# A change to a kernel

A Trainium2 kernel in raw Bass. Each change is traced through the code before it is run; then its result is given, and at the end why.

## The inputs

From the reference program:

~~~python
D_MODEL = 1024
BATCH = 1
SEQ = 512
DEPTH = 1
N_META = 16
EPS = 1e-6
ATT_HEADS = 8
ATT_HEAD_DIM = 64
ATT_WIDTH = ATT_HEADS * ATT_HEAD_DIM
Q_BLOCK = 128
HGRN_HEADS = 8
HGRN_K = 128
HGRN_V = 128
HGRN_KEY_WIDTH = HGRN_HEADS * HGRN_K
HGRN_WIDTH = HGRN_HEADS * HGRN_V
HGRN_CHUNK = 64
N_GROUPS = 4
EXPERTS_PER_GROUP = 8
N_EXPERTS = N_GROUPS * EXPERTS_PER_GROUP
TOP_K = 2
EXPERT_FF = 512
MOE_BLOCK = 128
IN_SIZES = (ATT_WIDTH, ATT_WIDTH, ATT_WIDTH, ATT_HEADS, HGRN_KEY_WIDTH, HGRN_KEY_WIDTH, HGRN_WIDTH, HGRN_WIDTH, D_MODEL, D_MODEL)
IN_WIDTH = sum(IN_SIZES)
D_FF = 2816
FOURIER_GROUPS = 8
FOURIER_GROUP_DIM = 64
D_FOURIER = FOURIER_GROUPS * FOURIER_GROUP_DIM
D_SCONV = 512
SCONV_WIDTH = 3
DN_HEADS = 4
DN_HEAD_DIM = 128
D_DN = DN_HEADS * DN_HEAD_DIM
DN_CONV_WIDTH = 3
CHUNK = 64
N_BRANCH = 3
PROJ_SIZES = (D_FOURIER, 3 * D_SCONV, 3 * D_DN, D_DN, 2 * DN_HEADS, 2 * DN_HEADS, N_BRANCH * D_MODEL)
_drawn_inputs = setup_inputs
def setup_inputs(seed=0):
    out = dict(first_inputs(seed))
    for name, value in second_inputs(seed + 1).items():
        if name != "x":
            out[name + "_2"] = value
    return out
def setup_inputs(seed=0):
    import zlib
    import numpy as np
    out = dict(_drawn_inputs(seed))
    spreads = {}
    factors = {'hgrn_norm_w': 3.416, 'b_router_group': 6.093, 'b_router_expert': 4.662, 'dn_norm_2': 3.91}
    for name, (base, spread) in spreads.items():
        noise = np.random.default_rng([zlib.crc32(name.encode()), seed]).standard_normal(out[name].shape)
        drawn = base * np.exp(spread * noise) if base else spread * noise
        out[name] = jnp.asarray(drawn.astype(out[name].dtype))
    for name, factor in factors.items():
        out[name] = (out[name] * factor).astype(out[name].dtype)
    return out
~~~

## The kernel

This version passes the check below. Parts that the changes do not touch are left out, as marked.

~~~python
from contextlib import ExitStack
import numpy as np
import concourse.bass as bass
from concourse import mybir
F32 = mybir.dt.float32
F32R = mybir.dt.float32r
I32 = mybir.dt.int32
U32 = mybir.dt.uint32
ALU = mybir.AluOpType
ACT = mybir.ActivationFunctionType
AX = mybir.AxisListType.X
MUL, ADD, SUB, MAX = ALU.mult, ALU.add, ALU.subtract, ALU.max
D, NM, S, L = 1024, 16, 512, 528
# ... lines 14 to 34 left out
    at, n = {}, 0
    for name, w in widths.items():
        at[name] = n
# ... lines 38 to 86 left out
    def next(self):
        self.n += 1
        return self.sem
# ... lines 90 to 92 left out
    def at(self, n):
        return self.sem, self.base + n
    def last(self):
        return self.sem, self.base + self.n
class Signals:
    def __init__(self, nc):
        self.nc, self.idle, self.open, self.count = nc, {}, [], 0
    def take(self, engine, name):
        idle = self.idle.setdefault(engine, [])
        if idle:
            sem, base = idle.pop(0)
        else:
            self.count += 1
            sem, base = self.nc.alloc_semaphore(f"{engine}_{name}{self.count}"), 0
        s = Sig(sem, base, engine)
        self.open.append(s)
        return s
    def pe(self, name):
        return self.take("pe", name)
    def dve(self, name):
        return self.take("dve", name)
    def act(self, name):
        return self.take("act", name)
    def pool(self, name):
        return self.take("pool", name)
    def dma(self, name):
        return self.take("dma", name)
    def pdma(self, name):
        return self.take("pdma", name)
# ... lines 122 to 126 left out
class K:
    def __init__(self, nc, a, out):
        self.nc, self.a, self.out = nc, a, out
        self.P, self.V, self.A, self.G, self.SP = nc.tensor, nc.vector, nc.scalar, nc.gpsimd, nc.sync
        self.sig = Signals(nc)
        self.ps = nc.alloc_psum_tensor("ps", [128, 8, 512], F32).ap()
# ... lines 133 to 138 left out
        sb = self.sb
# ... lines 140 to 151 left out
    def sb(self, name, shape, dt=F32):
        return self.nc.alloc_sbuf_tensor(name, shape, dt).ap()
    def both(self, name, shape, st=None):
        at = -(-self.nc.sbuf_base // 32) * 32
        x = st.enter_context(self.nc.sbuf_tensor(name, shape, F32)).ap() if st else self.sb(name, shape)
        return x, self.nc.alloc_sbuf_tensor_at(name + "r", shape, F32R, offset=at).ap()
    def at(self, name, shape, offset, dt=F32):
        return self.nc.alloc_sbuf_tensor_at(name, shape, dt, offset=offset).ap()
# ... lines 160 to 162 left out
        return self.P.matmul(out, lhsT, rhs, start=start, stop=stop, skip_group_check=True)
    def tr(self, out, in_):
        n = in_.shape[0]
        return self.P.transpose(out, in_, self.ident[:n, :n])
# ... lines 167 to 172 left out
    def take(self, *banks):
        for value in dict.fromkeys(v for b in banks for v in self.until[b]):
            self.P.wait_ge(*value)
        for b in banks:
            self.until[b] = ()
    def give(self, banks, *values):
        for b in banks:
            self.until[b] = values
    def busy(self, b, n):
        self.take(b)
        for _ in range(n):
            self.mm(self.ps[:, b, 0:128], self.ones, self.ones, True, True)
    def pair(self, n=3):
        b = 2 * (self.turn % n)
        self.turn += 1
        self.take(b, b + 1)
# ... lines 189 to 295 left out
class Norm:
# ... lines 297 to 313 left out
    def sum_pe(self, m):
        k = self.k
        if m == 0:
            k.take(6, 7)
# ... lines 318 to 330 left out
    def gathered_pe(self, before=0, behind=0):
        k = self.k
        k.take(6, 7)
# ... lines 334 to 351 left out
        k.A.activation(rb, rb, ACT.Exp, scale=-0.5).then_inc(self.root.next(), 1)
# ... lines 353 to 365 left out
class Entry:
# ... lines 367 to 394 left out
    def sum_pe(self):
        k, b = self.k, 6 if self.r0 == 0 else 7
        banks = tuple(range(b, 8))
        k.take(*banks)
# ... lines 399 to 411 left out
        k.A.activation(rb, rb, ACT.Exp, scale=-0.5).then_inc(self.root.next(), 1)
class Split:
    def __init__(self, k, name):
        self.k, self.place, self.size, self.before = k, [], [], {}
# ... lines 416 to 428 left out
    def cast_act(self, i):
        if i < len(self.place):
            self.k.A.wait_ge(*self.k.there(self.place[i]))
            self.k.A.copy(self.halves(i)[0], self.part(i)).then_inc(self.cast.next(), 1)
# ... lines 433 to 442 left out
        self.before[i] = j
# ... lines 444 to 452 left out
class Parts:
    def __init__(self, k, name):
        self.k, self.high, self.low = k, k.sig.act("high" + name), k.sig.dve("low" + name)
    def high_act(self, src, h, *values, scale=1.0):
        after(self.k.A, *values)
        (self.k.A.copy(h, src) if scale == 1.0 else self.k.A.mul(h, src, scale)).then_inc(self.high.next(), 1)
# ... lines 459 to 505 left out
class Attention:
    TODO = [(p, j, q) for p in range(4) for j in range(2) for q in range(4)]
    def __init__(self, k, st, norm, parts, oaT):
        self.ahead = None
        self.k, self.norm, self.parts, self.oaT = k, norm, parts, oaT
        sb = lambda name, shape: st.enter_context(k.nc.sbuf_tensor(name, shape, F32)).ap()
# ... lines 512 to 514 left out
        self.prob, self.probT = sb("P", [128, 3, L]), sb("PT", [128, 3, 5, 128])
# ... lines 516 to 520 left out
        self.exp, self.turn_act, self.o_out = sig.act("exp"), sig.act("turn"), sig.act("o")
        self.gate_dve, self.ones_set, self.k_out = sig.dve("gate"), sig.dve("ones"), sig.dve("k")
        self.top, self.recip, self.prob_out, self.turn_dve = (sig.dve(n) for n in ("top", "recip", "prob", "turn"))
        self.vd, self.vd_out, self.vturn = k.sq[:, 1, :], sig.act("vd"), sig.pe("vturn")
# ... lines 525 to 528 left out
        self.bank = {}
# ... lines 530 to 536 left out
        k, P = self.k, self.k.P
# ... lines 538 to 555 left out
    def project_pe(self, p):
# ... lines 557 to 569 left out
        k.give((b, b + 1), self.vd_out.at(p + 1))
        self.bank["vturn", p] = b = k.pair()
        P = k.P
        P.wait_ge(*self.vd_out.at(p + 1))
        if p == 0:
            P.wait_ge(*k.ld_con.last())
        for m in range(4):
            k.tr(k.ps[:, b, 128 * m:128 * m + 128], self.vd[:, NM + 128 * m:NM + 128 * m + 128])
        k.tr(k.ps[0:NM, b + 1, 0:128], self.vd[:, 0:NM]).then_inc(self.vturn.next(), 1)
        k.give((b, b + 1), self.v_out.at(p + 1))
    def score_pe(self, n):
        k, P = self.k, self.k.P
# ... lines 582 to 594 left out
    def turn_pe(self, n):
        k, P = self.k, self.k.P
# ... lines 597 to 599 left out
        for m in range(q + 1):
            k.tr(k.ps[:, b, 128 * m:128 * m + 128], self.prob[:, u, NM + 128 * m:NM + 128 * m + 128])
        k.tr(k.ps[0:NM, b + 1, 0:128], self.prob[:, u, 0:NM]).then_inc(self.turned.next(), 1)
        k.give((b, b + 1), self.turn_dve.at(n + 1), self.turn_act.at(n + 1))
    def value_pe(self, n):
        k, P = self.k, self.k.P
# ... lines 606 to 608 left out
        P.wait_ge(*self.turn_act.at(n + 1))
        if n % 8 == 0:
            k.take(6)
# ... lines 612 to 618 left out
    def act(self):
        k, A = self.k, self.k.A
# ... lines 621 to 626 left out
        A.activation(f1, f1, ACT.Exp, scale=-1.0).then_inc(g.next(), 1)
        A.wait_ge(*g.last())
        A.activation(f1, f1, ACT.Ln, bias=1.0).then_inc(g.next(), 1)
        self.project_act(0)
        for n in range(len(self.TODO) + 2):
# ... lines 632 to 641 left out
            if 1 <= n <= len(self.TODO):
                m = n - 1
                A.wait_ge(*self.turned.at(m + 1))
                A.copy(self.probT[0:NM, m % 3, 0, :], k.ps[0:NM, self.bank["turn", m] + 1, 0:128]).then_inc(
                    self.turn_act.next(), 1)
            if n >= 2 and (n - 2) % 8 == 7:
                p = (n - 2) // 8
                A.wait_ge(*self.value.at(n - 1))
                A.copy(self.oaT[:, p, :], k.ps[:, 6, :]).then_inc(self.o_out.next(), 1)
    def score_view(self, b, q):
        return self.k.ps[:, b:b + 2, :].rearrange("p a c -> p (a c)")[:, 512 - NM - 128 * q:640]
    def project_act(self, p):
        k, A, i = self.k, self.k.A, p % 2
# ... lines 655 to 664 left out
        A.copy(two(self.vd), k.wide(self.bank["v", p])).then_inc(self.vd_out.next(), 1)
        b = self.bank["vturn", p]
        A.wait_ge(*self.vturn.at(p + 1))
        A.copy(self.va[:, i, 1:5, :].rearrange("p a c -> p (a c)"), k.ps[:, b, :])
        A.copy(self.va[0:NM, i, 0, :], k.ps[0:NM, b + 1, 0:128]).then_inc(self.v_out.next(), 1)
# ... lines 670 to 719 left out
        k, G = self.k, self.k.G
        G.wait_ge(*self.gate_dve.at(5))
        for p in range(4):
            if p >= 2:
                G.wait_ge(*self.value.at(8 * (p - 1)))
            G.dma_start(self.ka[64:65, p % 2], self.fx[2 * p:2 * p + 2, 2, :]).then_inc(self.c_row[p % 2].landing(), 16)
class Branch:
    def __init__(self, k, st, oaT):
        self.k, self.oaT = k, oaT
        self.gt = st.enter_context(k.nc.sbuf_tensor("gt", [128, 2, S], F32)).ap()
        sig = k.sig
        self.prod = sig.pe("bprod")
        self.sigm, self.mixed = sig.act("bsigm"), sig.dve("bmixed")
        self.part, self.chunk, self.bank = {}, {}, {}
    def load(self, W, m):
        k = self.k
        self.W = W
        self.part[m] = W.load(k.a["w_oa"][m, :, 0:1024])
        self.chunk[m] = k.loads
        k.load(k.a["w_oa"][m, :, 1024:1536], 512, self.prod.at(m + 1))
    def pe(self, m, pair):
        k, P = self.k, self.k.P
        wh, wl = self.W.halves_pe(self.part[m])
        self.bank["gate", m] = b = pair()
        for t in range(8):
            for p, (w, x) in enumerate(((wh, k.uh), (wh, k.ul), (wl, k.uh))):
                ins = k.mm(k.ps[:, b, :], w[t], x[:, t, NM:L], t == 0 and p == 0, t == 7 and p == 2)
            if t < 7:
                yield 1
        ins.then_inc(self.W.used.next(), 1)
        k.give((b, b + 1), self.sigm.at(m + 1))
        yield 1
        w = k.chunk(self.chunk[m])
        P.wait_ge(*k.there(self.chunk[m]))
        self.bank["prod", m] = b = pair()
        for t in range(4):
            ins = k.mm(k.ps[:, b, :], w[:, 128 * t:128 * t + 128], self.oaT[:, t, :], t == 0, t == 3)
            if t < 3:
                yield 1
        ins.then_inc(self.prod.next(), 1)
        k.give((b, b + 1), self.mixed.at(m + 1))
    def act(self, m):
        k, A, i = self.k, self.k.A, self.part[m]
        self.W.ahead_act(i)
        for _ in range(7):
            yield 1
        k.table(ACT.Tanh)
        A.wait_ge(*self.W.used.at(i + 1))
        A.activation(self.gt[:, m % 2, :], k.ps[:, self.bank["gate", m], :], ACT.Tanh,
                     scale=0.5).then_inc(self.sigm.next(), 1)
        for _ in range(4):
            yield 1
    def dve(self, m):
        k, V = self.k, self.k.V
        self.W.ahead_dve(self.part[m])
        for _ in range(11):
            yield 1
        V.wait_ge(*self.sigm.at(m + 1))
        V.wait_ge(*self.prod.at(m + 1))
        if m == 0:
            V.wait_ge(*k.spilled.last())
        V.scalar_tensor_tensor(out=k.hT[:, m, NM:L], in0=self.gt[:, m % 2, :], scalar=1.0,
                               in1=k.ps[:, self.bank["prod", m], :], op0=ADD, op1=MUL).then_inc(self.mixed.next(), 1)
class Fill:
    def __init__(self):
        self.rest = []
    def __call__(self, n):
        while n and self.rest:
            if next(self.rest[0], None) is None:
                self.rest.pop(0)
            n -= 1
def load_head(k, W, part, h):
    for n in "fqvg":
        x = "qfvg".index(n)
        part[n, h] = W.load(k.a["w_hg"][h, :, 1024 * x:1024 * x + 1024])
class Hgrn:
    def __init__(self, k, st, oh, branch, W, part, ahead):
        self.k, self.oh, self.branch, self.ahead = k, oh, branch, ahead
        sb = lambda name, shape: st.enter_context(k.nc.sbuf_tensor(name, shape, F32)).ap()
        self.q, self.g = sb("hq", [128, 2, S]), sb("hg", [128, 3, S])
# ... lines 800 to 806 stand in the diff
        sig = k.sig
        self.vd, self.vd_out, self.vturn = k.sq[:, 1, :], sig.act("hvd"), sig.pe("hvturn")
        self.lvl, self.diag = sig.pe("hlevel"), sig.pe("hdiag")
        self.kturn, self.kv, self.o_pe, self.sum = sig.pe("hkturn"), sig.pe("hkv"), sig.pe("ho"), sig.pe("hsum")
        self.lbe, self.q_out, self.f_sig, self.f_log = (sig.act(n) for n in ("hlb", "hq", "hfsig", "hflog"))
        self.v_out, self.g_sig, self.E_out, self.kd_exp = (sig.act(n) for n in ("hv", "hgsig", "hE", "hkdexp"))
        self.d_exp, self.kdt_out, self.o_sq, self.root = (sig.act(n) for n in ("hdexp", "hkdt", "hosq", "hroot"))
        self.lb, self.f_val, self.k_out = (sig.dve(n) for n in ("hlb", "hfval", "hk"))
        self.zero = sig.pool("hzero")
        self.b_out, self.qe_out, self.kd_sub, self.kd_out = (sig.dve(n) for n in ("hb", "hqe", "hkdsub", "hkd"))
        self.d_sub, self.K_out, self.Q_out = sig.dve("hdsub"), sig.dve("hK"), sig.dve("hQ")
        self.sc_out, self.dg_out, self.S_out, self.o_out = (sig.dve(n) for n in ("hsc", "hdg", "hS", "ho"))
        self.gn, self.fin, self.o_log = sig.dve("hgn"), sig.dve("hfin"), sig.act("holog")
        self.sigs = [self.fin, branch.mixed, branch.sigm, self.root]
        self.W, self.part = W, part
        self.bank = {}
        self.np = self.nr = 0
    def pair(self):
        b = 2 * (self.np % 2)
        self.np += 1
        self.k.take(b, b + 1)
        return b
    def row(self):
        b = 4 + self.nr % 2
        self.nr += 1
        self.k.take(b)
        return b
    def sp(self):
        k = self.k
        for h in range(10):
            if 0 < h < 8:
                load_head(k, self.W, self.part, h)
            for m in BESIDE[h]:
                self.branch.load(self.W, m)
    def pool(self):
        G = self.k.G
        G.memset(self.Kl, 0.0).then_inc(self.zero.next(), 1)
        G.memset(self.sc, 0.0).then_inc(self.zero.next(), 1)
    def pe(self):
        fill = Fill()
        for h in range(10):
            fill.rest += ([self.project_pe(h)] if h < 8 else []) + [self.branch.pe(m, self.pair) for m in BESIDE[h]]
            for n in range(8 if h else 0):
                if h < 9:
                    self.level_pe(h - 1, n)
                fill(STEPS[h][0])
                if h >= 2:
                    self.output_pe(h - 2, n)
                fill(STEPS[h][1])
            fill(1000)
    def product_pe(self, n, h, r0, free):
        k, W = self.k, self.W
        wh, wl = W.halves_pe(self.part[n, h])
        self.bank[n, h] = b = self.pair()
        for t in range(8):
# ... lines 862 to 885 stand in the diff
            P.wait_ge(*self.k_out.at(h + 1))
            self.bank["diag", h] = b = self.row()
            for c in range(4):
                ins = k.mm(k.ps[:, b, 128 * c:128 * c + 128], self.kk[:, i, NM + 128 * c:NM + 128 * c + 128],
                           self.q[:, i, 128 * c:128 * c + 128], True, True)
            ins.then_inc(self.diag.next(), 1)
            k.give((b,), self.dg_out.at(h + 1))
            return
        n = beat - 1
        self.bank["level", h, n] = b = self.row()
        P.wait_ge(*self.Q_out.at(7 * h + n + 1))
        for c in range(4):
            ins = k.mm(k.ps[:, b, 64 * c:64 * c + 64], self.Kl[:, n, 128 * c:128 * c + 128],
# ... lines 899 to 911 stand in the diff
            k.take(6, 7)
            P.wait_ge(*self.kdt_out.at(h + 1))
            k.mm(k.ps[:, 7, 0:128], self.kdt[0:NM, i, 0, :], self.vv[0:NM, i3, 0, :], True, True)
            for c in range(3):
                o = 128 * (c + 1)
                ins = k.mm(k.ps[:, 7, o:o + 128], self.kdt[:, i, c + 1, :], self.vv[:, i3, c + 1, :], True, True)
            ins.then_inc(self.kv.next(), 1)
        if 1 <= beat <= 4:
            c = beat - 1
            if c == 0:
                P.wait_ge(*self.qe_out.at(h + 1))
            dst = k.ps[:, 6, 128 * c:128 * c + 128]
            k.mm(dst, self.vv[:, i3, c + 1, :], self.sc[:, i, 128 * c:128 * c + 128], True, False)
            P.wait_ge(*self.S_out.at(4 * h + c + 1))
            k.mm(dst, self.St[:, i, :], self.qe[:, i, 128 * c:128 * c + 128], False, True).then_inc(self.o_pe.next(), 1)
        if beat == 4:
            k.give((7,), self.S_out.at(4 * h + 4))
            k.give((6,), self.o_out.at(h + 1))
        if beat == 6:
            self.bank["sum", h] = b = self.row()
            P.wait_ge(*self.o_sq.at(h + 1))
            k.mm(k.ps[:, b, :], k.ones, k.sq[:, 0, 0:S], True, True).then_inc(self.sum.next(), 1)
            k.give((b,), self.o_log.at(h + 1))
    def act(self):
        A, lbv = self.k.A, self.lbv
        self.k.table(ACT.Exp)
        A.wait_ge(*self.lb.at(3))
        A.activation(lbv[:, 1, :], lbv[:, 1, :], ACT.Exp).then_inc(self.lbe.next(), 1)
        A.activation(lbv[:, 2, :], lbv[:, 2, :], ACT.Exp).then_inc(self.lbe.next(), 1)
        fill = Fill()
        for h in range(10):
            fill.rest += ([self.project_act(h)] if h < 8 else []) + [self.branch.act(m) for m in BESIDE[h]]
            for n in range(8 if h else 0):
                if h == 9 and n in (4, 5):
# ... lines 946 to 964 stand in the diff
    FUNC = {"f": ACT.Sigmoid, "g": ACT.Tanh}
    def project_act(self, h):
        k, A, i, i3 = self.k, self.k.A, h % 2, h % 3
        yield from self.product_act("f", h)
        A.activation(two(self.fs), k.wide(self.bank["f", h]), ACT.Sigmoid).then_inc(self.f_sig.next(), 1)
        yield 1
        self.W.ahead_act(self.part["q", h])
        yield 1
        yield 1
        k.table(ACT.Ln)
        A.wait_ge(*self.f_val.at(h + 1))
        A.activation(self.lf, self.fs, ACT.Ln).then_inc(self.f_log.next(), 1)
        k.table(ACT.Tanh)
        for _ in range(5):
            yield 1
        A.wait_ge(*self.W.used.at(self.part["q", h] + 1))
        A.mul(self.q[:, i, :], k.ps[:, self.bank["q", h], :], 128.0 ** -0.5).then_inc(self.q_out.next(), 1)
        yield 1
        yield from self.product_act("v", h)
        A.copy(two(self.vd), k.wide(self.bank["v", h])).then_inc(self.vd_out.next(), 1)
        yield 1
# ... lines 986 to 996 stand in the diff
            self.k.table(ACT.Exp)
        if n == 0:
            A.wait_ge(*self.b_out.at(h + 1))
            A.activation(self.E[:, i, :], self.bb[:, i, :], ACT.Exp).then_inc(self.E_out.next(), 1)
        if n < 7:
            d = self.dd[:, n % 2, :]
            A.wait_ge(*self.d_sub.at(14 * h + 2 * n + 2))
            A.activation(d, d, ACT.Exp).then_inc(self.d_exp.next(), 1)
        if n == 1:
            A.wait_ge(*self.kd_sub.at(2 * h + 2))
            A.activation(self.kd[:, i, :], self.kd[:, i, :], ACT.Exp).then_inc(self.kd_exp.next(), 1)
# ... lines 1008 to 1015 stand in the diff
            A.wait_ge(*self.o_out.at(h + 1))
            A.activation(k.sq[:, 0, 0:S], self.oo[:, i, :], ACT.Square).then_inc(self.o_sq.next(), 1)
    def root_act(self, h):
        k, A = self.k, self.k.A
        k.table(ACT.Ln)
        A.wait_ge(*self.sum.at(h + 1))
        if h:
            A.wait_ge(*self.fin.at(h))
        rb = k.rb[:, 0:S]
        A.activation(rb, k.ps[:, self.bank["sum", h], :], ACT.Ln, bias=k.eps[:, 0:1], scale=1.0 / 128).then_inc(
            self.o_log.next(), 1)
        A.wait_ge(*self.o_log.last())
        A.activation(rb, rb, ACT.Exp, scale=-0.5).then_inc(self.root.next(), 1)
    def dve(self):
        k, V = self.k, self.k.V
        l0, l1 = k.vec["lb"][:, 0:8], k.vec["lb"][:, 8:16]
        m, x0, x1 = (self.lbv[:, j, :] for j in range(3))
        lb = self.lb
        V.tensor_tensor(m, l0, l1, MAX).then_inc(lb.next(), 1)
        V.wait_ge(*lb.last())
        V.tensor_tensor(x0, l0, m, SUB).then_inc(lb.next(), 1)
        V.tensor_tensor(x1, l1, m, SUB).then_inc(lb.next(), 1)
        V.wait_ge(*self.lbe.at(2))
        V.tensor_tensor(x1, x0, x1, ADD).then_inc(lb.next(), 1)
        V.wait_ge(*lb.last())
        V.reciprocal(x1, x1).then_inc(lb.next(), 1)
        V.wait_ge(*lb.last())
        V.tensor_tensor(x0, x0, x1, MUL).then_inc(lb.next(), 1)
        V.wait_ge(*lb.last())
        V.tensor_scalar(self.omv, x0, -1.0, 1.0, MUL, ADD).then_inc(lb.next(), 1)
        V.tensor_scalar(self.hn, k.vec["hn"], 0.5, None, MUL).then_inc(lb.next(), 1)
        fill = Fill()
        for h in range(10):
            fill.rest += ([self.project_dve(h)] if h < 8 else []) + [self.branch.dve(m) for m in BESIDE[h]]
            for n in range(8 if h else 0):
                if h == 9 and n in (4, 5):
                    self.ahead.rest_dve(n - 4)
                if h < 9:
                    self.level_dve(h - 1, n)
                fill(STEPS[h][0])
                if h >= 2:
                    self.output_dve(h - 2, n)
                fill(STEPS[h][1])
            fill(1000)
    def project_dve(self, h):
        k, V, W, i = self.k, self.k.V, self.W, h % 2
        W.ahead_dve(self.part["f", h])
        for _ in range(7):
            yield 1
        V.wait_ge(*self.f_sig.at(h + 1))
        if h == 0:
            V.wait_ge(*self.lb.at(8))
        V.tensor_scalar(self.fs, self.fs, self.omv[:, h:h + 1], self.lbv[:, 1, h:h + 1], MUL, ADD).then_inc(
            self.f_val.next(), 1)
        V.wait_ge(*self.f_val.last())
        if h >= 2:
            V.wait_ge(*self.K_out.at(7 * (h - 1)))
        V.tensor_scalar(self.kk[:, i, :], self.fs, -1.0, 1.0, MUL, ADD).then_inc(self.k_out.next(), 1)
        yield 1
        W.ahead_dve(self.part["q", h])
        for _ in range(4):
            yield 1
        V.wait_ge(*self.f_log.at(h + 1))
        V.tensor_tensor_scan(self.bb[:, i, :], k.con["rst"], self.lf, 0.0, MUL, ADD).then_inc(self.b_out.next(), 1)
        for _ in range(4):
            yield 1
        for n in "vg":
            W.ahead_dve(self.part[n, h])
            for _ in range(8):
                yield 1
        yield 1
    def level_dve(self, h, n):
        k, V, i = self.k, self.k.V, h % 2
        bb, kd = self.bb[:, i, :], self.kd[:, i, :]
        hs = 64 >> n
        if n < 7:
            nb = S // (2 * hs)
            blocks = lambda x: x.rearrange("p (n x) -> p n x", n=nb)
            B, d3 = blocks(bb[:, NM:L]), blocks(self.dd[:, n % 2, :])
            ref = B[:, :, hs - 1:hs].to_broadcast([128, nb, hs])
# ... lines 1096 to 1099 left out
        if n == 0:
# ... lines 1101 to 1103 left out
            V.tensor_tensor(kd[:, NM:L].rearrange("p (c x) -> p c x", c=4),
                            late[:, :, 127:128].to_broadcast([128, 4, 128]), late, SUB).then_inc(self.kd_sub.next(), 1)
            V.tensor_tensor(kd[:, 0:NM], bb[:, NM - 1:NM].to_broadcast([128, NM]), bb[:, 0:NM], SUB).then_inc(
# ... lines 1107 to 1116 left out
        if n == 2:
            V.wait_ge(*self.kd_exp.at(h + 1))
            V.tensor_tensor(kd, kd, self.kk[:, i, :], MUL).then_inc(self.kd_out.next(), 1)
# ... lines 1120 to 1131 left out
        V.wait_ge(*(self.sc_out if n else self.dg_out).last())
# ... lines 1133 to 1137 left out
        ins.then_inc(self.sc_out.next(), 1)
    def output_dve(self, h, n):
        k, V, i, i3 = self.k, self.k.V, h % 2, h % 3
# ... lines 1141 to 1152 left out
        if n == 7:
            rb = k.rb[:, 0:S]
            V.wait_ge(*self.root.at(h + 1))
            V.scalar_tensor_tensor(out=rb, in0=self.g[:, i3, :], scalar=1.0, in1=rb, op0=ADD, op1=MUL).then_inc(
# ... lines 1157 to 1163 left out
        sb = lambda n: st.enter_context(k.nc.sbuf_tensor(n, [128, 8, S], F32R)).ap()
# ... lines 1165 to 1171 left out
        self.bank = {}
# ... lines 1173 to 1175 left out
        self.bank[i] = b = k.pair()
# ... lines 1177 to 1209 left out
        k, A, W = self.k, self.k.A, self.W
# ... lines 1211 to 1320 left out
class Route:
    def __init__(self, k, st, mix, nxt):
        self.k, self.mix, self.norm, self.nxt = k, mix, mix.nrm, nxt
        sb = lambda name, shape, dt=F32: st.enter_context(k.nc.sbuf_tensor(name, shape, dt)).ap()
# ... lines 1325 to 1353 left out
        self.bank = {}
    def pe(self):
        k, P = self.k, self.k.P
# ... lines 1357 to 1395 left out
    def row_pe(self, i):
        k = self.k
        self.bank["row", i] = b = k.pair()
        for x in range(8):
            ins = k.tr(k.ps[:, b + x // 4, 128 * (x % 4):128 * (x % 4) + 128],
# ... lines 1401 to 1404 left out
        A, ps, b = self.k.A, self.k.ps, self.bank["row", i]
# ... lines 1406 to 1409 left out
    def act(self):
        k, A = self.k, self.k.A
        self.norm.root_act()
        A.wait_ge(*self.tturn.at(1))
        A.copy(self.rt, k.ps[:, self.bank["lturn"] + 1, 0:4]).then_inc(self.rooted.next(), 1)
# ... lines 1415 to 1587 left out
class Experts:
# ... lines 1589 to 1591 left out
        sb = lambda name, shape, dt=F32: st.enter_context(k.nc.sbuf_tensor(name, shape, dt)).ap()
# ... lines 1593 to 1657 left out
    def to_pe(self, n):
        k, b, (q, m) = self.k, self.bank("to", n), divmod(n, 8)
        k.take(b)
# ... lines 1661 to 1667 left out
    def rows_pe(self, e):
        k, b = self.k, self.bank("x", e)
        k.take(b)
# ... lines 1671 to 1676 left out
    def product_pe(self, what, e, x, chunk, n, ready, used, *free):
        k, b = self.k, self.bank(what, e)
        k.take(b)
# ... lines 1680 to 1690 left out
    def turn_pe(self, e):
        k, b = self.k, self.bank("h", e)
        k.take(b)
# ... lines 1694 to 1699 left out
    def act(self):
        k, A = self.k, self.k.A
        self.rows_act(0)
        for e in range(NE + 1):
# ... lines 1704 to 1716 left out
            if e:
# ... lines 1718 to 1721 left out
                A.copy(self.yb[q % 2][p:p + 64, 0:512], k.ps[0:64, self.bank("out", e - 1), :]).then_inc(
                    self.y_act.next(), 1)
                if e > NE - 2:
                    A.wait_ge(*self.y_act.at(e))
                    A.copy(self.yh[q % 2][p:p + 64, 0:512], self.yb[q % 2][p:p + 64, 0:512]).then_inc(self.high.next(), 1)
                elif p:
                    A.wait_ge(*self.y_dve.at(e))
                    A.wait_ge(*self.y_act.at(e))
                    A.copy(self.yh[q % 2], self.yb[q % 2]).then_inc(self.high.next(), 1)
        self.ahead.cast_act(1)
        self.ahead.cast_act(2)
    def rows_act(self, e):
        k, A = self.k, self.k.A
# ... lines 1735 to 1737 left out
        A.copy(self.xT[:, e % 2].rearrange("p a c -> p (a c)"), k.ps[:, self.bank("x", e), :]).then_inc(
# ... lines 1739 to 1812 left out
class Overflow:
    def __init__(self, k, st, route):
        self.k, self.route, self.idx, self.ov = k, route, route.more, route.ov
        sb = lambda name, shape, dt=F32: st.enter_context(k.nc.sbuf_tensor(name, shape, dt)).ap()
# ... lines 1817 to 1862 left out
    def pe(self):
        k, P = self.k, self.k.P
        P.wait_ge(*self.got.at(16))
        for x in range(8):
            ins = k.tr(k.ps[:, 0, 64 * x:64 * x + 64], self.xg[:, 128 * x:128 * x + 128])
# ... lines 1868 to 1877 left out
        for x in range(4):
            ins = k.tr(k.ps[:, 3, 64 * x:64 * x + 64], self.hb[:, 1, 128 * x:128 * x + 128])
# ... lines 1880 to 1893 left out
        k, A = self.k, self.k.A
# ... lines 1895 to 1919 left out
class BlockEnd:
# ... lines 1921 to 1947 left out
    def meta_pe(self):
        k = self.k
        k.take(7)
# ... lines 1951 to 1956 left out
        k, A, rb = self.k, self.k.A, self.k.rb[:, 0:NM]
# ... lines 1958 to 1961 left out
        A.activation(rb, rb, ACT.Exp, scale=-0.5).then_inc(self.mroot.next(), 1)
    def act(self, added, W):
        k, A = self.k, self.k.A
        A.wait_ge(*self.small.at(6))
        A.copy(k.uh[:, :, 0:NM], self.um).then_inc(self.mhigh.next(), 1)
# ... lines 1967 to 2028 left out
    def sum_pe(self):
        k = self.k
        k.take(6)
# ... lines 2032 to 2040 left out
        k.A.activation(rb, rb, ACT.Exp, scale=-0.5).then_inc(self.root.next(), 1)
# ... lines 2042 to 2048 left out
        self.bank = b = k.pair(4)
# ... lines 2050 to 2058 left out
        k.A.activation(r, r, ACT.Exp, scale=-0.5).then_inc(self.rroot.next(), 1)
# ... lines 2060 to 2099 left out
class Ffn:
# ... lines 2101 to 2104 left out
        sb = lambda n, shape, dt=F32: st.enter_context(k.nc.sbuf_tensor(n + name, shape, dt)).ap()
# ... lines 2106 to 2118 left out
        self.bank = {}
# ... lines 2120 to 2142 left out
    def give(self, b, value):
        self.k.give((b, b + 1) if self.r0 == 0 else (b,), value)
# ... lines 2145 to 2161 left out
    def fourth_pe(self):
# ... lines 2163 to 2172 left out
        self.bank[3] = b = 6
        k.turn += 1
        for j in (1, 0):
            k.take(b + j)
# ... lines 2177 to 2182 left out
    def pe(self):
# ... lines 2184 to 2187 left out
        for g in range(3):
            nt = self.NT[g]
            for j in range(nt):
                for x in range(2):
# ... lines 2192 to 2195 left out
                    if r0 and i < 7:
                        b = 2 * i - 7
                        k.take(b)
# ... lines 2199 to 2313 left out
class Tail:
# ... lines 2315 to 2327 left out
        self.bank = {}
# ... lines 2329 to 2340 left out
    def product_pe(self, x, m):
# ... lines 2342 to 2345 left out
        k.take(b)
# ... lines 2347 to 2352 left out
    def pe(self):
# ... lines 2354 to 2360 left out
        k.take(6)
# ... lines 2362 to 2365 left out
        k.take(7)
# ... lines 2367 to 2380 left out
        k.A.activation(rb, rb, ACT.Exp, scale=-0.5).then_inc(self.root.next(), 1)
# ... lines 2382 to 2475 left out
class Decays:
    def __init__(self, k, st):
        self.k = k
        sb = lambda name, shape: st.enter_context(k.nc.sbuf_tensor(name, shape, F32)).ap()
# ... lines 2480 to 2489 left out
        self.bank = {}
    def pe1(self, W, i, xh, xl):
        k, P = self.k, self.k.P
# ... lines 2493 to 2496 left out
    def logits_pe(self):
        k, P = self.k, self.k.P
        self.bank["logit"] = b = 6
        k.take(6)
        P.wait_ge(*self.row_out.at(1))
        for n in range(NC2):
            ins = k.tr(k.ps[0:C2, b, 16 * n:16 * n + 16], self.bl[:, C2 * n:C2 * n + C2])
# ... lines 2504 to 2508 left out
        k, A, y = self.k, self.k.A, self.tmp[:, 1]
# ... lines 2510 to 2516 left out
        A.activation(y, y, ACT.Exp, scale=-1.0).then_inc(self.soft.next(), 1)
        A.wait_ge(*self.soft.last())
        A.activation(y, y, ACT.Ln, bias=1.0).then_inc(self.soft.next(), 1)
# ... lines 2520 to 2537 left out
    def pe2(self):
        k, P = self.k, self.k.P
        P.wait_ge(*self.g_out.at(1))
        self.bank["cums"] = b = 7
        k.take(7)
# ... lines 2543 to 2559 left out
        A = self.k.A
# ... lines 2561 to 2564 left out
class ConvFourier:
    def __init__(self, k, st, norm, gains, sc, fo, dec):
        self.k, self.norm, self.gains, self.sc, self.fo, self.dec = k, norm, gains, sc, fo, dec
        sb = lambda name, shape: st.enter_context(k.nc.sbuf_tensor(name, shape, F32)).ap()
# ... lines 2569 to 2579 left out
        self.sc_out, self.cs_out = sig.dve("csc"), sig.dve("ccs")
# ... lines 2581 to 2583 left out
        self.sigs = [self.sc_out, self.fo_out, self.parts.low, *dec.sigs]
        self.bank = {}
# ... lines 2586 to 2608 left out
        k, P, W, dec = self.k, self.k.P, self.W, self.dec
# ... lines 2610 to 2653 left out
    def act(self):
        k, A = self.k, self.k.A
        W = self.W
        for j in range(4):
# ... lines 2658 to 2662 left out
            A.copy(two(self.uf[:, i, 0:L]), k.wide(self.bank[j, 3])).then_inc(self.f_out.next(), 1)
            W.ahead_act(part[0])
            A.wait_ge(*W.used.at(part[0] + 1))
            if j >= 2:
                A.wait_ge(*self.sc_out.at(j - 1))
            A.copy(two(self.bt[:, i]), k.wide(self.bank[j, 0])).then_inc(self.b_out.next(), 1)
            W.ahead_act(part[1])
            A.wait_ge(*W.used.at(part[1] + 1))
            A.copy(two(self.ct[:, i]), k.wide(self.bank[j, 1])).then_inc(self.c_out.next(), 1)
# ... lines 2672 to 2684 left out
        for j in range(4):
# ... lines 2686 to 2688 left out
            A.copy(self.cq[:, j % 2, :], k.ps[:, self.bank["big", j] + 1, 0:LF]).then_inc(self.q_out.next(), 1)
    def dve(self):
# ... lines 2691 to 2695 left out
        for j in range(4):
# ... lines 2697 to 2731 left out
            V.tensor_tensor(self.sc[:, j, :], self.sc[:, j, :], rb, MUL).then_inc(self.sc_out.next(), 1)
# ... lines 2733 to 2764 left out
class Gates:
# ... lines 2766 to 2772 left out
        self.part, self.chunk, self.bank = {}, {}, {}
# ... lines 2774 to 2784 left out
        self.bank[what, m] = b = pair()
# ... lines 2786 to 2795 left out
        self.bank[what, m] = b = pair()
# ... lines 2797 to 2810 left out
        yield from self.out_pe("S", m, tiles(kt(w[:, 512:1024], 4), 4), self.sc, NM, pair, self.s_mul.at(m + 1))
        yield from self.gate_pe("d", m, pair, self.sigm.at(3 * m + 3))
    def act(self, m):
        k, A, W, gt = self.k, self.k.A, self.W, self.gt
        for j, what in enumerate("fs"):
            for _ in range(4):
                yield 1
            W.ahead_act(self.part[what, m])
            for _ in range(3):
# ... lines 2820 to 2826 left out
        for _ in range(8 + 4):
            yield 1
        W.ahead_act(self.part["d", m])
        for _ in range(3):
# ... lines 2831 to 2835 left out
    def dve(self, m):
        k, V, W, gt = self.k, self.k.V, self.W, self.gt
        mg = k.hT[:, m, NM:L]
        for what in "fs":
            for _ in range(5):
                yield 1
            W.ahead_dve(self.part[what, m])
            for _ in range(3):
                yield 1
        for _ in range(3):
# ... lines 2846 to 2851 left out
        for _ in range(4):
            yield 1
        V.wait_ge(*self.prod.at(2 * m + 2))
        V.scalar_tensor_tensor(out=gt[:, 1, :], in0=gt[:, 1, :], scalar=1.0, in1=k.ps[:, self.bank["S", m], :], op0=ADD,
                               op1=MUL).then_inc(self.s_mul.next(), 1)
# ... lines 2857 to 2859 left out
        for _ in range(5):
            yield 1
        W.ahead_dve(self.part["d", m])
        for _ in range(3):
            yield 1
    def pool(self, m):
        k, G = self.k, self.k.G
        for _ in range(31):
# ... lines 2868 to 2873 left out
class DeltaNet:
    def __init__(self, k, st, dn, dec, gates):
        self.k, self.dn, self.dec, self.gates = k, dn, dec, gates
        sb = lambda name, shape: st.enter_context(k.nc.sbuf_tensor(name, shape, F32)).ap()
# ... lines 2878 to 2913 left out
        self.weights, self.bank = {}, {}
# ... lines 2915 to 2927 left out
    def one(self):
        b = self.nb % 4
        self.nb += 1
        self.k.take(b)
        return b
    def pair(self):
# ... lines 2934 to 2936 left out
        self.k.take(b, b + 1)
        return b
    def beside(self):
        b = 4 + 2 * (self.ns % 2)
        self.ns += 1
        self.k.take(b, b + 1)
# ... lines 2943 to 2952 left out
    def at(self, x, d, n):
        return x[:, d, C2 * n:C2 * n + C2]
# ... lines 2955 to 2963 left out
        k, P = self.k, self.k.P
# ... lines 2965 to 2987 left out
        self.bank[n, h] = b = self.beside()
# ... lines 2989 to 3016 left out
    def prepare_pe(self, h, fill):
        k, P = self.k, self.k.P
        for y, n in enumerate("vk"):
            x = self.source(n, h)
            P.wait_ge(*(self.unit.at(2 * h + 1) if y else self.silu.at(3 * h + 3)))
            for g in range(2):
                self.bank["turn", h, y, g] = b = self.one()
                for c in range(3):
                    c0 = C2 * (3 * g + c)
                    ins = k.tr(k.ps[0:C2, b, 128 * c:128 * c + 128], x[:, c0:c0 + C2])
# ... lines 3027 to 3039 left out
    def decay_pe(self, h, fill):
        k, P, dec = self.k, self.k.P, self.dec
# ... lines 3042 to 3057 left out
        for d in range(2):
# ... lines 3059 to 3061 left out
            for n in range(NC2):
                ins = k.tr(self.part(b, n, C2), self.at(self.TT, d, n))
            ins.then_inc(self.turn0.next(), 1)
            k.give((b, b + 1), self.t_at(h, 0, d))
    def invert_pe(self, h, m, fill):
        k, P = self.k, self.k.P
# ... lines 3068 to 3085 left out
        for d in range(2 if m < 6 else 0):
# ... lines 3087 to 3090 left out
            for n in range(NC2):
                ins = k.tr(self.part(b, n, C2), self.at(self.TT, d, n))
# ... lines 3093 to 3095 left out
        k, P = self.k, self.k.P
# ... lines 3097 to 3111 left out
        k, P = self.k, self.k.P
# ... lines 3113 to 3144 left out
        k, P = self.k, self.k.P
# ... lines 3146 to 3151 left out
        k, A = self.k, self.k.A
# ... lines 3153 to 3170 left out
    def z_act(self, h):
        k, A, i = self.k, self.k.A, self.weights["z", h]
        for _ in range(4):
            yield 1
        self.W.ahead_act(i)
        for _ in range(3):
# ... lines 3177 to 3183 left out
    def row_act(self, n, h, x):
        k, A = self.k, self.k.A
        A.wait_ge(*self.W.used.at(self.weights[n, h] + 1))
        A.copy(two(self.xb[:, x, 1:L + 1]), k.wide(self.bank[n, h])).then_inc(self.x_out.next(), 1)
# ... lines 3188 to 3196 left out
        k, A = self.k, self.k.A
# ... lines 3198 to 3203 left out
        A.activation(k.rb, k.rb, ACT.Exp, scale=-0.5).then_inc(self.root.next(), 1)
    def project_act(self, h):
        k, A, W = self.k, self.k.A, self.W
        late = 4 if h else 0
        for _ in range(late):
            yield 1
        W.ahead_act(self.weights["k", h])
        for _ in range(7 - late):
# ... lines 3212 to 3216 left out
        for _ in range(4):
# ... lines 3218 to 3222 left out
        for _ in range(2):
# ... lines 3224 to 3227 left out
        for _ in range(2):
            yield 1
        self.root_act(h, 0)
        for _ in range(2):
# ... lines 3232 to 3235 left out
        for _ in range(3):
# ... lines 3237 to 3244 left out
    def prepare_act(self, h, fill):
        k, A = self.k, self.k.A
        for y, dst in enumerate((self.vt, self.kt)):
            A.wait_ge(*self.turn.at(4 * h + 2 * y + 2))
            A.copy(dst[:, 3:6, :].rearrange("p a c -> p (a c)"),
# ... lines 3250 to 3252 left out
        A.copy(two(self.KK[:, 0, :]), self.row(self.bank["kk", h, 0])).then_inc(self.kk_out.next(), 1)
        fill(4)
    def decay_act(self, h, fill):
        k, A = self.k, self.k.A
# ... lines 3257 to 3266 left out
        for d in range(2):
            fill(5)
            A.wait_ge(*self.turn0.at(2 * h + d + 1))
            A.copy(two(self.T[:, d, :]), self.row(self.bank["t", h, 0, d])).then_inc(self.t_out.next(), 1)
    def invert_act(self, h, m, fill):
        k, A = self.k, self.k.A
        for d in range(2):
# ... lines 3274 to 3277 left out
            A.copy(two(self.P1[:, d, :]), self.row(self.bank["mm1", h, m, d])).then_inc(self.p1_out.next(), 1)
        fill(3)
        for d in range(2 if m < 6 else 0):
# ... lines 3281 to 3283 left out
            A.copy(two(self.T[:, d, :]), self.row(self.bank["t", h, m, d])).then_inc(self.t_out.next(), 1)
    def solve_act(self, h, d):
        k, A = self.k, self.k.A
        for g in range(2):
            A.wait_ge(*self.u_pe.at(4 * h + 2 * d + g + 1))
            A.copy(self.u[:, d, 3 * g:3 * g + 3, :].rearrange("p a c -> p (a c)"),
                   k.ps[0:C2, self.bank["u", h, d, g], 0:384]).then_inc(self.u_out.next(), 1)
        A.wait_ge(*self.w_pe.at(2 * h + d + 1))
        A.copy(two(self.wT[:, d, :]), k.wide(self.bank["w", h, d])).then_inc(self.w_out.next(), 1)
    def step_act(self, h, step, d, fill):
        k, A = self.k, self.k.A
# ... lines 3295 to 3298 left out
        if step < 3:
            A.wait_ge(*self.o_pe.at(12 * h + 2 * step + d + 1))
            A.copy(self.of[:, C2 * n:C2 * n + C2], k.ps[:, self.bank["o", h, step, d], 0:C2]).then_inc(
                self.of_out.next(), 1)
    def finish_act(self, h, fill):
        k, A = self.k, self.k.A
# ... lines 3305 to 3313 left out
        A.activation(rb, rb, ACT.Exp, scale=-0.5).then_inc(self.oroot.next(), 1)
# ... lines 3315 to 3335 left out
    def z_dve(self, h):
        for _ in range(5):
            yield 1
        self.W.ahead_dve(self.weights["z", h])
        for _ in range(3):
# ... lines 3341 to 3352 left out
    def project_dve(self, h):
        W = self.W
        late = 5 if h else 0
        for _ in range(late):
            yield 1
        W.ahead_dve(self.weights["k", h])
        for _ in range(8 - late):
            yield 1
        self.conv_dve("k", h, 0, *([self.kk.at(2 * h)] if h else []))
        for _ in range(5):
            yield 1
        W.ahead_dve(self.weights["q", h])
        for _ in range(3):
# ... lines 3366 to 3368 left out
        for _ in range(4):
# ... lines 3370 to 3373 left out
        for _ in range(3):
# ... lines 3375 to 3449 left out
        S = self.Sd[:, d, :]
# ... lines 3451 to 3471 left out
    def pool(self):
        for h in range(4):
            for d in range(2):
                self.decay_pool(h, d)
            for m in (2 * h, 2 * h + 1):
                for _ in self.gates.pool(m):
# ... lines 3478 to 3493 left out
class MixerEnd:
# ... lines 3495 to 3505 left out
        self.bank = {}
# ... lines 3507 to 3523 left out
    def pe(self):
        k, P, heads = self.k, self.k.P, self.net.dn_out
# ... lines 3526 to 3529 left out
        for m in range(8):
# ... lines 3531 to 3533 left out
            k.take(b)
# ... lines 3535 to 3550 left out
    def act(self):
        k, A, W, y = self.k, self.k.A, self.W, self.gb
# ... lines 3553 to 3556 left out
        for m in range(8):
            W.ahead_act(m)
            if m % 2:
                A.wait_ge(*W.used.at(m + 1))
                A.copy(y[:, m, NM:L], k.ps[:, self.bank["o", m], :]).then_inc(self.y_act.next(), 1)
# ... lines 3562 to 3621 left out
        sb = lambda name, n: st.enter_context(k.nc.sbuf_tensor(name, [128, 4, n], F32)).ap()
# ... lines 3623 to 3664 left out
    A = np.asarray
# ... lines 3666 to 3689 left out
    at = lambda j, t: w[:, :, s[j] + 128 * t:s[j] + 128 * t + 128]
# ... lines 3691 to 3717 left out
    at = lambda j, m: w[:, :, s2[j] + 128 * m:s2[j] + 128 * m + 128]
# ... lines 3719 to 3759 left out
~~~

## The check

Each version is built for the chip and then run in the instruction-level simulator with its race detector on. The run must end, and the outputs must be finite and agree with the reference within bounds. A version can fail by a data race, a semaphore race, a deadlock, NaN or inf, wrong values, a read of memory that it has not written, or a refusal by the build. The simulator fills memory that was never written with NaN and refuses most reads of bytes that still belong to an earlier tile.

## Change 1, to the kernel above

~~~diff
--- before.py
+++ after.py
@@ -800,7 +800,7 @@
         self.fs, self.kk, self.lf = sb("hfs", [128, L]), sb("hk", [128, 2, L]), sb("hlf", [128, L])
         self.bb, self.vv = sb("hb", [128, 2, L]), sb("hv", [128, 3, 5, 128])
         self.E, self.qe, self.kd = sb("hE", [128, 2, L]), sb("hqe", [128, 2, S]), sb("hkd", [128, 2, L])
-        self.kdt, self.dd = sb("hkdt", [128, 2, 5, 128]), sb("hdd", [128, 2, S])
+        self.kdt, self.dd = sb("hkdt", [128, 2, 4, 128]), sb("hdd", [128, 2, S])
         self.Kl, self.Ql, self.sc = sb("hKl", [128, 7, S]), sb("hQl", [128, 7, 256]), sb("hsc", [128, 2, S])
         self.St, self.oo = sb("hS", [128, 2, 128]), sb("ho", [128, 2, S])
         self.lbv, self.omv, self.hn = sb("lbv", [128, 3, 8]), sb("omv", [128, 8]), sb("hnh", [128, 1])
@@ -862,24 +862,28 @@
             for p, (w, x) in enumerate(((wh, k.uh), (wh, k.ul), (wl, k.uh))):
                 for j, (c0, c1) in enumerate(split(r0, L)):
                     ins = k.mm(k.ps[:, b + j, 0:c1 - c0], w[t], x[:, t, c0:c1], t == 0 and p == 0, t == 7 and p == 2)
+            if n == "g" and t == 4:
+                self.vturn_pe(h)
             if t < 7:
                 yield 1
         ins.then_inc(W.used.next(), 1)
         k.give((b, b + 1), free.at(h + 1))
         yield 1
     def project_pe(self, h):
-        k, P = self.k, self.k.P
         yield from self.product_pe("f", h, 0, self.f_sig)
         yield from self.product_pe("q", h, NM, self.q_out)
         yield from self.product_pe("v", h, 0, self.vd_out)
         yield from self.product_pe("g", h, NM, self.g_sig)
+        yield 1
+    def vturn_pe(self, h):
+        k = self.k
         self.bank["vturn", h] = b = self.pair()
-        P.wait_ge(*self.vd_out.at(h + 1))
+        self.np += 1
+        k.P.wait_ge(*self.vd_out.at(h + 1))
         for m in range(4):
             k.tr(k.ps[:, b, 128 * m:128 * m + 128], self.vd[:, NM + 128 * m:NM + 128 * m + 128])
         k.tr(k.ps[0:NM, b + 1, 0:128], self.vd[:, 0:NM]).then_inc(self.vturn.next(), 1)
         k.give((b, b + 1), self.v_out.at(h + 1))
-        yield 1
     def level_pe(self, h, beat):
         k, P, i = self.k, self.k.P, h % 2
         if beat == 0:
@@ -899,13 +903,13 @@
                        self.Ql[:, n, 64 * c:64 * c + 64], True, True)
         ins.then_inc(self.lvl.next(), 1)
         k.give((b,), self.sc_out.at(7 * h + n + 1))
-        if beat == 7:
-            k.take(4, 5)
+        if beat == 5:
+            k.take(7)
             P.wait_ge(*self.kd_out.at(h + 1))
-            for c in range(4):
-                k.tr(k.ps[:, 4, 128 * c:128 * c + 128], self.kd[:, i, NM + 128 * c:NM + 128 * c + 128])
-            k.tr(k.ps[0:NM, 5, 0:128], self.kd[:, i, 0:NM]).then_inc(self.kturn.next(), 1)
-            k.give((4, 5), self.kdt_out.at(h + 1))
+            for c in range(3):
+                k.tr(k.ps[:, 7, 128 * c:128 * c + 128], self.kd[:, i, NM + 128 * c:NM + 128 * c + 128])
+            k.tr(k.ps[0:NM, 7, 384:512], self.kd[:, i, 0:NM]).then_inc(self.kturn.next(), 1)
+            k.give((7,), self.kdt_out.at(h + 1))
     def output_pe(self, h, beat):
         k, P, i, i3 = self.k, self.k.P, h % 2, h % 3
         if beat == 0:
@@ -946,19 +950,21 @@
                     self.ahead.cast_act(n - 4)
                 if h < 9:
                     self.level_act(h - 1, n)
+                if h < 9 and n == 6:
+                    self.turn_act(h - 1)
                 if h >= 2:
                     self.output_act(h - 2, n)
                 fill(STEPS[h][0])
                 if h >= 2 and n == 6:
                     self.root_act(h - 2)
-                if h < 9 and n == 7:
-                    self.turn_act(h - 1)
                 fill(STEPS[h][1])
             fill(1000)
     def product_act(self, n, h):
         self.W.ahead_act(self.part[n, h])
-        for _ in range(7):
+        for t in range(7):
             yield 1
+            if n == "g" and t == 4:
+                self.vturn_act(h)
         if n in self.FUNC:
             self.k.table(self.FUNC[n])
         self.k.A.wait_ge(*self.W.used.at(self.part[n, h] + 1))
@@ -986,11 +992,12 @@
         yield from self.product_act("g", h)
         A.activation(self.g[:, i3, :], k.ps[:, self.bank["g", h], :], ACT.Tanh, scale=0.5).then_inc(self.g_sig.next(), 1)
         yield 1
-        b = self.bank["vturn", h]
+        yield 1
+    def vturn_act(self, h):
+        k, A, i3, b = self.k, self.k.A, h % 3, self.bank["vturn", h]
         A.wait_ge(*self.vturn.at(h + 1))
         A.copy(self.vv[:, i3, 1:5, :].rearrange("p a c -> p (a c)"), k.ps[:, b, :])
         A.copy(self.vv[0:NM, i3, 0, :], k.ps[0:NM, b + 1, 0:128]).then_inc(self.v_out.next(), 1)
-        yield 1
     def level_act(self, h, n):
         A, i = self.k.A, h % 2
         if n < 7:
@@ -1008,8 +1015,8 @@
     def turn_act(self, h):
         k, A, i = self.k, self.k.A, h % 2
         A.wait_ge(*self.kturn.at(h + 1))
-        A.copy(self.kdt[:, i, 1:5, :].rearrange("p a c -> p (a c)"), k.ps[:, 4, :])
-        A.copy(self.kdt[0:NM, i, 0, :], k.ps[0:NM, 5, 0:128]).then_inc(self.kdt_out.next(), 1)
+        A.copy(self.kdt[:, i, 1:4, :].rearrange("p a c -> p (a c)"), k.ps[:, 7, 0:384])
+        A.copy(self.kdt[0:NM, i, 0, :], k.ps[0:NM, 7, 384:512]).then_inc(self.kdt_out.next(), 1)
     def output_act(self, h, n):
         k, A, i = self.k, self.k.A, h % 2
         if n == 5:
~~~

### Trace

1. The hunks in order.
 - `kdt` goes from 5 to 4 blocks in its third dimension.
 - `product_pe` calls `vturn_pe(h)` inside the "g" product, after t == 4. `vturn_pe` holds the old transposes plus `self.np += 1`. `project_pe` keeps its final yield.
 - `level_pe` moves the kd transposes from beat 7, banks 4 and 5, to beat 5, bank 7, with 3 blocks plus the meta block at columns 384:512.
 - `act` calls `turn_act` at n == 6, before `output_act`.
 - `product_act` calls `vturn_act` after its fifth yield of "g".
 - `turn_act` reads bank 7 only.

2. Shapes of `kdt`. `turn_act` writes `kdt[:, i, 1:4, :]` from `ps[:, 7, 0:384]`, which is 3 × 128 = 384 on both sides. The meta copy is [16, 128] from columns 384:512, exactly the region the fourth transpose writes. The reader is `self.kdt[:, i, c + 1, :]` with `for c in range(3)`, so blocks 1, 2, 3, plus block 0 on partitions 0:NM. The old block 4 had no printed reader. Nothing unwritten is read, and the tensor shrinks by 2 × 128 × 4 = 1024 bytes per partition.

3. Can the kd transposes overwrite kv in bank 7? In iteration h = 2, `output_pe(0, 0)` takes 6 and 7 and writes kv. `output_pe(0, 4)` waits `S_out.at(4)`, then gives bank 7 with `S_out.at(4)`. `level_pe(1, 5)` follows on PE and does `k.take(7)`, which waits the same value. The old version guarded bank 7's next kv write by that same value, so it covers the last reader. Middle trip h = 5: head 3 gives `S_out.at(16)` and head 4 takes after it. At h = 1 no output runs; `take(7)` uses the value left by an earlier phase, which must complete without Hgrn.

4. Can the next kv overwrite the kd transposes? `give((7,), kdt_out.at(h + 1))` is followed in the next iteration by `output_pe` beat 0, `k.take(6, 7)`, which waits it. For head 7 the transposes are in iteration 8 and kv in iteration 9. Beats 6 and 7 do not touch bank 7. The four transposes use disjoint columns and accumulate nothing, so a cleared has_written bit is harmless.

5. Is `kd` ready by beat 5, and does an ACT wait close a cycle? `kd_out` comes from `level_dve` n == 2, which needs `kd_exp` from ACT n == 1. PE beat 5 also waits `Q_out.at(7h + 5)`, produced from ACT's level 4 exponential. ACT waits `kturn` only at n == 6, after levels 0 to 6 and the fills of beats 0 to 5. PE reaches `kturn` before its own beat-5 fill. Each PE prerequisite lies earlier on ACT than the new wait, so no cycle appears.

6. Reuse of `kdt[:, i]`. Head h' overwrites what head h'−2 used. That head's kv ran at beat 0 of iteration h'+1; the new transposes are at beat 5 of the same iteration, later on PE. The Trainium skill's PSUM page states that matmuls start and complete in program order, so `kturn` covers the older read. For h' = 2 this is iteration 3: kv of head 0 was in iteration 2, one iteration earlier than just stated, so the margin is larger; the kv beside the new transposes is head 1's and reads the other slot.

7. Rows 4 and 5 lose one `take(4, 5)`. Does a row now lack a guard? Iteration 2 allocates the diag row and six level rows, the sum row at beat 6, then the level row at beat 7. The next diag takes the sum row and waits `o_log`; beat 1 takes the beat-7 row and waits its `sc_out`. Every use goes through `row()`, which takes. At the end one row holds `o_log.at(8)` and the other `sc_out.at(56)`; 7 × 8 = 56 is the number of levels, so the value is reached.

8. Pair allocation. From np = 0: f gets 0, q 2, v 0, g 2, vturn 0, then the skip makes np = 6. The next pair is 0 and waits `v_out`; the one after is 2 and waits `g_sig`. vturn always gets the pair opposite to g, because no branch generator runs inside the project generator (`Fill` runs `rest[0]` alone). The g accumulation sits in its own bank `b`, and first_mm clears only the bank written, by the PSUM page. The local `b` and `ins` in `product_pe` are untouched, so `W.used` still sits on the t == 7 matmul.

9. Step alignment. PE: f steps 0–7, q 8–15, v 16–23, g from 24; vturn is in step 28. ACT: the `vd` copy is in step 23, `vturn_act` in step 29. PE waits `vd_out.at(h + 1)`, issued by ACT five steps before; ACT waits `vturn.at(h + 1)`, issued a step before. vturn's `take` sees `vd_out`, the same value. Totals stay 33 yields on PE and on ACT, so later fills do not shift.

10. Could `vv` be written too early? Head h writes slot h % 3, last read by head h−3 at beats 0 to 4 of iteration h−1. PE issues vturn in iteration h, after those reads, and ACT waits it. Forward, PE reads `vv` after `kdt_out.at(h + 1)`, which ACT raises an iteration after `v_out`; ACT is strict FIFO. The `vd` buffer is rewritten only after ACT has waited `vturn` for the earlier head.

11. DVE's kd rewrite at n == 0 has its guard in lines left out. The transposes only move earlier, so any wait on `kturn` or `kdt_out` is met sooner. In `vturn_act` the names `k`, `A`, `i3`, `b` are bound; in `project_pe` the removed locals are unused.

12. Forecast: no printed line leads to a failure. The riskiest new access is the transpose into bank 7 at beat 5 beside the state updates; `k.take(7)` on `S_out.at(4h + 4)` before it, and `take(6, 7)` on `kdt_out` after it, close both sides. The remaining risk is in the lines left out, mainly layouts that could depend on the smaller tensor.

Verdict before the run: it passes the check (chance of passing: 89 in 100).

### Result

The version failed with a data race.

~~~text
RaceCondition: Single-core race (core 0)
READ(hsc) without proper synchronization with prior op WRITE(hsc) which is DVE instruction #807, but this READ is only synchronized with DVE instructions through #806.
Prior Instruction I-5612 : DVE CopyPredicated wait:S[dve_hsc51]>=55 out=[dt.float32@hsc_set+513:[[1024, 128], [2, 64]]] in=[dt.int32@con_set+1280:[[1940, 128], [1, 64]], dt.float32@ps_set+2048:[[4096, 128], [1, 64]]] 
Current Instruction I-4147 :  PE Matmult wait:S[dve_top30]>=40 out=[dt.float32@ps_set+3072:[[4096, 128], [1, 128]]] in=[dt.float32@hsc_set+512:[[1024, 128], [1, 128]], dt.float32@hv_set+768:[[1920, 128], [1, 128]]] start_tensor_calc=True stop_tensor_calc=False tile_size=(128, 128) tile_position=(0, 0) 
~~~

## Trying a fix

The reader is `output_pe(7, 1)` on PE: it reads `hsc` slot 1, chunk 0, and `hv` slot 1. The prior write is DVE's `CopyPredicated` waiting for `hsc` at 55, so it belongs to level 56 = 7 × 7 + 7, the last of head 7. PE's `qe_out.at(8)` wait does not cover it. In the old beat 7, `k.take(4, 5)` waited `sc_out.at(7h + 7)` just after the level's `give`; the change deleted that. Heads 0 to 6 stay covered, since `level_pe(h + 1, 1)` takes that row before `output_pe(h, 1)`. Iteration 9 has no `level_pe`, so head 7 has nothing. A repair can make PE wait for the seventh `sc_out` of the head before reading `sc`. The reader is the place: it needs no bank, and one line serves every head.

~~~diff
--- before.py
+++ after.py
@@ -925,4 +925,5 @@
             if c == 0:
                 P.wait_ge(*self.qe_out.at(h + 1))
+                P.wait_ge(*self.sc_out.at(7 * h + 7))
             dst = k.ps[:, 6, 128 * c:128 * c + 128]
             k.mm(dst, self.vv[:, i3, c + 1, :], self.sc[:, i, 128 * c:128 * c + 128], True, False)
~~~

The value 7h + 7 is the one the old `take(4, 5)` waited for, and 56 is reached for head 7. DVE issues the head's last level in iteration h + 1 and PE waits in iteration h + 2, so no cycle is expected; heads 0 to 6 already wait for it through `row()`. The risk is a second ordering that the deleted `take` or the later `kturn` carried for a left-out line; the printed accesses show none. Chance of passing: 88 in 100.

The patched version passed the check.

The pass confirms that PE lacked an order after head 7's last score write. It cures the fault on the program checked (the patched version was not run on a chip). For heads 0 to 6 the new wait asks for a value that PE has already waited for, so it adds no order there, and all of the change is kept. The same wait at beat 7 of `level_pe`, where the old take had it, should also serve (not run).

## Why change 1 failed

The simulator's race detector asks that a read of SBUF on one engine be ordered after the write on another by semaphore waits, directly or through a chain over other engines. Before the change, a take of PSUM banks 4 and 5 did this for `self.sc` as a side effect, on every head. The Trainium skill's architecture page states that engines run independently and synchronize only through semaphores, so a chip is exposed too (not run): PE could use stale scores.

The trace in hindsight. Step 7 holds for the banks but stopped short. It asked whether a row lacked a guard on its bank after one `take(4, 5)` was lost, and showed that each later `row()` call takes. It did not ask what else the removed take ordered.

It even found that one row ends holding "`sc_out.at(56)`", and closed on "so the value is reached". Reached is not waited for: the only `row()` of iteration 9 is the sum row at beat 6, and the reads of `self.sc` in `output_pe(7, ...)` begin at beat 1. By then PE has waited for `kdt_out.at(8)`, but ACT raises that after PE transposes that no longer follow the score wait.

Step 3 followed `output_pe` for bank 7 only, and step 10 followed its `vv` operand; no step followed its `sc` operand. Step 12 then named bank 7 as the riskiest access, which was the wrong place, and its claim that "no printed line leads to a failure" was false: the deleted take and the read of `self.sc` are both printed. Step 6 first put the kv of head h'−2 in iteration h'+1, which is false; it runs in iteration h', as the end of that step says, and the failure does not turn on it.

To carry over. When a change moves or removes a bank take, list the semaphore values it waited for and find every later read or write that relied on them, SBUF operands included, on that engine and on engines that wait for its later work. Repeat this for the last head, where the calls that would take the bank next no longer run.
